# A change to a kernel

A Trainium2 kernel in raw Bass. Each change is traced through the code before it is run; then its result is given, and at the end why.

## The inputs

From the reference program:

~~~python
D_MODEL = 1024
BATCH = 1
SEQ = 256
DEPTH = 1
DIFF_HEADS = D_MODEL // 256
DIFF_QK_DIM = 64
DIFF_V_DIM = 2 * DIFF_QK_DIM
DIFF_WIDTH = DIFF_HEADS * DIFF_V_DIM
MOBA_HEADS = D_MODEL // 128
MOBA_HEAD_DIM = 64
MOBA_WIDTH = MOBA_HEADS * MOBA_HEAD_DIM
MOBA_BLOCK = 256
MOBA_TOPK = 3
MIX_WIDTH = DIFF_WIDTH + MOBA_WIDTH
Q_BLOCK = 128
DIFF_QK_COLS = DIFF_HEADS * 2 * DIFF_QK_DIM
IN_COLS = 2 * DIFF_QK_COLS + DIFF_WIDTH + 3 * MOBA_WIDTH
REL_BUCKETS = 32
REL_MAX_DIST = 128
N_BIAS_COLS = 2 * DIFF_HEADS + MOBA_HEADS
PEER_HEADS = 8
PEER_NKEYS = 128
PEER_N_EXPERTS = PEER_NKEYS * PEER_NKEYS
PEER_KEY_DIM = 128
PEER_TOPK = 16
PEER_CHUNK = 128
NORM_EPS = 1e-6
NEG_INF = -1e30
kernel_name = 'hymba_diffattn_moba_peer_block'
_drawn_inputs = setup_inputs
def setup_inputs(seed: int = 0) -> dict:
    key = jax.random.key(seed)
    ks = jax.random.split(key, 18)
    D = D_MODEL
    f32 = jnp.float32
    nrm = lambda k, shape, s: jax.random.normal(k, shape, f32) * s
    return {
        'x': nrm(ks[0], (BATCH, SEQ, D), 1.0),
        'c': nrm(ks[1], (BATCH, D), 1.0),
        'rel_bias': nrm(ks[2], (REL_BUCKETS, N_BIAS_COLS), 0.5),
        'w_ada': nrm(ks[3], (DEPTH, D, 6 * D), D ** -0.5),
        'b_ada': nrm(ks[4], (DEPTH, 6 * D), 0.02),
        'norm1_g': 1.0 + nrm(ks[5], (DEPTH, D), 0.05),
        'w_in': nrm(ks[6], (DEPTH, D, IN_COLS), D ** -0.5),
        'diff_lambda': nrm(ks[7], (DEPTH, 4, DIFF_QK_DIM), 0.1),
        'diff_subln_g': 1.0 + nrm(ks[8], (DEPTH, DIFF_V_DIM), 0.05),
        'w_out': nrm(ks[9], (DEPTH, MIX_WIDTH, D), MIX_WIDTH ** -0.5),
        'norm2_g': 1.0 + nrm(ks[10], (DEPTH, D), 0.05),
        'peer_wq': nrm(ks[11], (DEPTH, D, PEER_HEADS * 2 * PEER_KEY_DIM), D ** -0.5),
        'peer_keys': nrm(ks[12], (DEPTH, PEER_HEADS, 2, PEER_NKEYS, PEER_KEY_DIM), PEER_KEY_DIM ** -0.5),
        'peer_u': nrm(ks[13], (DEPTH, PEER_N_EXPERTS, D), D ** -0.5),
        'peer_v': nrm(ks[14], (DEPTH, PEER_N_EXPERTS, D), PEER_HEADS ** -0.5),
        'final_g': 1.0 + nrm(ks[15], (D,), 0.05),
    }
def setup_inputs(seed=0):
    import zlib
    import numpy as np
    out = dict(_drawn_inputs(seed))
    spreads = {}
    factors = {}
    for name, (base, spread) in spreads.items():
        noise = np.random.default_rng([zlib.crc32(name.encode()), seed]).standard_normal(out[name].shape)
        drawn = base * np.exp(spread * noise) if base else spread * noise
        out[name] = __import__('jax').numpy.asarray(drawn.astype(out[name].dtype))
    for name, factor in factors.items():
        out[name] = (out[name] * factor).astype(out[name].dtype)
    return out
~~~

## The kernel

This version passes the check below. Parts that the changes do not touch are left out, as marked.

~~~python
from contextlib import ExitStack
import concourse.bass as bass
from concourse import mybir
P = 128
D = 1024
SEQ = 256
DC = D // P
TT = SEQ // P
DIFF_HEADS = 4
MOBA_HEADS = 8
DH = 64
GW = 256
MAPS = 2 * DIFF_HEADS + MOBA_HEADS
# ... lines 14 to 16 left out
HEADS = 8
TOPK = 16
# ... lines 19 to 21 left out
BLOCKS = 128
# ... lines 23 to 30 left out
LAST = 4
# ... lines 32 to 38 left out
GQ = GT // PT
NG = SEQ // GT
GP = 2
GATE_SCALE = 2.0 ** 14
G2_LOAD = 82
G2_SUM = 84
# ... lines 45 to 50 stand in the diff
LOG_BUCKETS = [16, 19, 21, 24, 27, 31, 35, 40, 46, 52, 59, 67, 77, 87, 99, 113]
PIECE = DC * D
ALU = mybir.AluOpType
ACT = mybir.ActivationFunctionType
AX = mybir.AxisListType
F32 = mybir.dt.float32
# ... lines 57 to 63 left out
def hybrid_peer_layer(nc, x, c_col, c_row, rel_t, w_mod, w_gate, cols, b_row, lam, final_g,
                      w_in, w_out, wq, keys_t, u_t, v_b, out):
    base = (nc.sbuf_base + 31) // 32 * 32
    with ExitStack() as ctx:
# ... lines 68 to 70 left out
        def sem(name):
            return ctx.enter_context(nc.semaphore(name))
        R = [0, PIECE, 2 * PIECE, 3 * PIECE, 4 * PIECE]
# ... lines 74 to 110 left out
        part = at("part", R[2] + 1280, [P, 2, HEADS, TOPK])
# ... lines 112 to 114 left out
        final_gb = at("final_gb", 0, [P, D])
        end_junk = at("end_junk", 1024, [P, TT, D])
        end_high = at("end_high", 8192, [P, D], F32R)
        end_split = at("end_split", 9216, [P, 2, SEQ], F32R)
        peer = at("peer", 4096, [P, TT, D])
# ... lines 120 to 133 left out
        xs = at("xs", X0, [P, TT, D])
        bias = at("bias", M0, [P, MAPS, SEQ])
# ... lines 136 to 147 left out
        g2b = at("g2b", G20, [P, D])
# ... lines 149 to 167 left out
        sq = sm("sq", [P, 4, TT])
        rstd = sm("rstd", [P, 3, TT])
        sq_cols = sm("sq_cols", [P, TT, D // GW])
# ... lines 171 to 178 left out
        eps_col = sq[:, 3, 0:1]
# ... lines 180 to 183 left out
        banks = ctx.enter_context(nc.psum_tensor("banks", [P, 8, 512], F32))
        bank = [banks[:, n, :] for n in range(8)]
        scratch = nc.dram_tensor("bias_table", [MAPS, TABLE], F32, kind="Internal")
        c_in, small_in, lam_sem, rel_in, g1row_in, g2row_in, fin_in = map(
            sem, ("c_in", "small_in", "lam_sem", "rel_in", "g1row_in", "g2row_in", "fin_in"))
        x_in = [sem(f"x_in{t}") for t in range(TT)]
        shift_in = [sem(f"shift_in{c}") for c in range(DC)]
        scale_in = [sem(f"scale_in{c}") for c in range(DC)]
        win0_in = [sem(f"win0_in{c}") for c in range(DC)]
        win1a_in = [sem(f"win1a_in{c}") for c in range(DC)]
        names = ("win1b", "win2", "g1a", "g1b", "sc2a", "sc2b", "sh2a", "wo", "wq0", "wq1", "keys")
        loaded = {n: sem(f"loaded_{n}") for n in names}
        raw_full = [sem(f"raw_full{n}") for n in range(RAW)]
        table_built, table_out, out_done = map(sem, ("table_built", "table_out", "out_done"))
        bias_in = [sem(f"bias_in{n}") for n in range(2)]
        const_ready, ones_ready, pool_step = map(sem, ("const_ready", "ones_ready", "pool_step"))
        cact_ready, squared, rooted, lam_exp, lam_ready = map(
            sem, ("cact_ready", "squared", "rooted", "lam_exp", "lam_ready"))
        v_step = sem("v_step")
        ada_step, sc2_read, sh2_read = map(sem, ("ada_step", "sc2_read", "sh2_read"))
        line_ready, line_spread = map(sem, ("line_ready", "line_spread"))
        crow_in, crow_ready, sc1_ready, sh1_ready, mod_ready = map(
            sem, ("crow_in", "crow_ready", "sc1_ready", "sh1_ready", "mod_ready"))
        var_ready, acc_ready, rows_ready, rows_read = map(sem, ("var_ready", "acc_ready", "rows_ready", "rows_read"))
        row_high = {n: sem(f"{n}_row_high") for n in ("win0", "win1a")}
        row_low = {n: sem(f"{n}_row_low") for n in ("win0", "win1a")}
        hh_high, hh_low, step_ready, step_low = map(sem, ("hh_high", "hh_low", "step_ready", "step_low"))
        chunk_done = sem("chunk_done")
        rstd_ready, xn_ready = map(sem, ("rstd_ready", "xn_ready"))
        xT_ready, hT_ready, proj_out = map(sem, ("xT_ready", "hT_ready", "proj_out"))
        group_high, out_low, query_low, group_done = map(
            sem, ("group_high", "out_low", "query_low", "group_done"))
        scores_ready, logits_ready, max_ready, exp_done, attn_ready = map(
            sem, ("scores_ready", "logits_ready", "max_ready", "exp_done", "attn_ready"))
        pT_ready, pT_out, pv_done, pv_out, head_sq, nat_ready = map(
            sem, ("pT_ready", "pT_out", "pv_done", "pv_out", "head_sq", "nat_ready"))
        mixT_ready, mix_high, mix_split, x1_ready = map(sem, ("mixT_ready", "mix_high", "mix_split", "x1_ready"))
        first_rows_done, second_left, second_right = map(sem, ("first_rows_done", "second_left", "second_right"))
        x2T_ready, h2T_even, h2T_odd, h2_high, h2_split = map(
            sem, ("x2T_ready", "h2T_even", "h2T_odd", "h2_high", "h2_split"))
        q_out, q_corr, q_sum, s_ready, s_out = map(sem, ("q_out", "q_corr", "q_sum", "s_ready", "s_out"))
        gate_max, gate_exp, chosen_ready, cT_ready, cT_out = map(
            sem, ("gate_max", "gate_exp", "chosen_ready", "cT_ready", "cT_out"))
        high_ready, pool_low, vector_low, block_used, act_out, late_act = map(
# ... lines 228 to 235 stand in the diff
        N_IN, N_OUT = 12, 4
        WO, WQ = N_IN, N_IN + N_OUT
        GIVES = [(kind, n * (GW if kind == "v" else 2)) for n in range(4) for kind in "qkv"]
        STEPS = [(g, e, quarter) for g in range(WHOLE, N_IN) for e in range(2) for quarter in range(4)]
        FIRST = 4
# ... lines 241 to 258 left out
        def high_at(n):
            return end_high[:, :] if n == STREAM - 1 else hi_t[:, n % HI, :]
        def split_at(j):
            return end_split[:, :, :] if j == BLOCKS - 1 else wsplit[:, j % WS]
# ... lines 263 to 279 left out
        def _(sp):
            def load(name, dst, src):
                sp.dma_start(dst[:, :, :], src).then_inc(loaded[name], 16)
            sp.dma_start(xs[:, 0, :], x[0:P, :]).then_inc(x_in[0], 16)
            sp.dma_start(c_line[:, :], c_row).then_inc(crow_in, 16)
            sp.dma_start(ccol[:, :], c_col).then_inc(c_in, 16)
            sp.dma_start(xs[:, 1, :], x[P:2 * P, :]).then_inc(x_in[1], 16)
            def load_mod(c):
                sp.dma_start(sh1_w[:, c, :], w_mod[0][:, c, :]).then_inc(shift_in[c], 16)
                sp.dma_start(sc1_w[:, c, :], w_mod[1][:, c, :]).then_inc(scale_in[c], 16)
            def load_win(c):
                sp.dma_start(full["win0"][:, c, :], w_in[0][:, c, :]).then_inc(win0_in[c], 16)
                sp.dma_start(full["win1a"][:, c, :], w_in[1][:, c, 0:D // 2]).then_inc(win1a_in[c], 16)
            def load_bias(kind):
                m = kind * UNITS // 2
                sp.dma_start(bias[:, m:m + MAPS // 2, :],
# ... lines 296 to 306 left out
            sp.dma_start(lam_in[:, :], lam.broadcast_to([P, 4 * DH])).then_inc(lam_sem, 16)
            sp.wait_ge(sc1_ready, DC)
            load("win1b", full["win1b"], w_in[1][:, :, D // 2:D])
            sp.wait_ge(table_out, 16)
            load_bias(0)
            sp.wait_ge(sh1_ready, DC)
# ... lines 313 to 315 left out
            sp.wait_ge(group_done, WHOLE)
            load("sc2b", sc2_w[1], w_mod[3][:, DC // 2:DC, :])
            sp.wait_ge(group_done, HALVED[-1] + 1)
            for n in range(2):
                load("g1" + "ab"[n], g1_w[n], w_gate[0][:, n * DC // 2:(n + 1) * DC // 2, :])
            sp.dma_start(g1b[:, :], b_row[0:1, :].broadcast_to([P, D])).then_inc(g1row_in, 16)
            sp.dma_start(g2b[:, :], b_row[1:2, :].broadcast_to([P, D])).then_inc(g2row_in, 16)
            sp.wait_ge(sc2_read, DC // 2)
            load("sh2a", sh2_full, w_mod[2])
            sp.wait_ge(acc_ready, 1)
            load("wo", full["wo"], w_out)
            sp.wait_ge(group_done, N_IN)
            load("wq0", full["wq0"], wq[0])
            sp.wait_ge(logits_ready, UNITS)
            load("keys", keys, keys_t)
            sp.wait_ge(sh2_read, DC)
            load("wq1", full["wq1"], wq[1])
            sp.wait_ge(h2_split, DC // 2)
            for n in range(STREAM):
                if n >= RAW:
                    sp.wait_ge(block_used, n - RAW + 1)
                sp.dma_start(raw[n % RAW][:, :], u_t[n] if n < BLOCKS else v_b[n - BLOCKS]
                             ).then_inc(raw_full[n % RAW], 16)
                if 0 <= n - BLOCKS - G2_LOAD < DC:
                    c = n - BLOCKS - G2_LOAD
                    sp.dma_start(g2_w[:, c, :], w_gate[1][:, c, :]).then_inc(shift_in[c], 16)
# ... lines 342 to 357 stand in the diff
            nc.gpsimd.iota(iota[:, :], [[1, P]], base=0, channel_multiplier=0,
                           allow_small_or_imprecise_dtypes=True).then_inc(const_ready, 1)
            nc.gpsimd.memset(ident[:, :], 0.0).then_inc(pool_step, 1)
            pool.wait_ge(pool_step, 1)
            nc.gpsimd.affine_select(out=ident[:, :], in_=ident[:, :], compare_op=ALU.not_equal, fill=1.0,
                                    base=0, pattern=[[-1, P]], channel_multiplier=1).then_inc(const_ready, 1)
            pool.dma_start(small_cols[:, :], cols).then_inc(small_in, 16)
# ... lines 365 to 372 left out
                                      ).then_inc(table_built, 1)
            pool.wait_ge(table_built, 2 + len(LOG_BUCKETS))
            pool.dma_start(scratch.ap(), table[:, :]).then_inc(table_out, 16)
            for n in range(POOL_LOW):
                if n in SORT_LOW:
                    continue
# ... lines 379 to 384 stand in the diff
                sc.wait_ge(ones_ready, 1)
                nc.scalar.activation(warm[:, n:n + 1], ones[:, 0:1], func)
            sc.wait_ge(crow_in, 16)
            nc.scalar.activation(c_line[:, :], c_line[:, :], ACT.Silu).then_inc(line_ready, 1)
            sc.wait_ge(c_in, 16)
            nc.scalar.activation(cact[:, :], ccol[:, :], ACT.Silu).then_inc(cact_ready, 1)
            warm_table(2, ACT.Sqrt)
            sc.wait_ge(x_in[0], 16)
            nc.scalar.activation(nat[:, 0, :], xs[:, 0, :], ACT.Square, accum_out=sq[:, 0, 0:1]).then_inc(squared, 1)
            sc.wait_ge(line_spread, 1)
            nc.scalar.activation(crow[:, 0:512], bank[0], ACT.Copy).then_inc(crow_ready, 1)
            sc.wait_ge(var_ready, 1)
            nc.scalar.activation(rstd[:, 0, :], sq[:, 0, :], ACT.Sqrt).then_inc(rooted, 1)
            sc.wait_ge(rstd_ready, 1)
            sc.wait_ge(squared, 1)
            for half in range(2):
                cols = slice(half * 512, (half + 1) * 512)
                for t in range(TT):
                    last = nc.scalar.activation(nat[:, t, cols], xs[:, t, cols], ACT.Copy, scale=rstd[:, 0, t:t + 1])
                last.then_inc(xn_ready, 1)
            def high_group(w):
# ... lines 406 to 408 left out
                nc.scalar.activation(high_slot(w)[:, :, :], full[name][:, :, col:col + GW], ACT.Copy
                                     ).then_inc(group_high, 1)
            def high_columns(dst, a, b, nth, place, src_ready, even, odd, done):
# ... lines 412 to 415 left out
                nc.scalar.activation(hT[:, c, :], bank[n][:, col:col + SEQ], ACT.Identity, scale=a[:, 0, c:c + 1],
                                     bias=a[:, 1, c:c + 1]).then_inc(even, 1)
                sc.wait_ge(even, b + 1)
                sc.wait_ge(odd, b + 1)
                nc.scalar.activation(dst[:, 0, c:c + 2, :], hT[:, c:c + 2, :], ACT.Copy).then_inc(done, 1)
            def proj_copy(g):
# ... lines 422 to 424 left out
                if kind == "v":
# ... lines 426 to 428 left out
                    nc.scalar.activation(v[:, :, n:n + GW], src.rearrange("p (t n) -> p t n", t=TT), ACT.Copy
                                         ).then_inc(proj_out, 1)
                else:
                    n += PAIRS if kind == "k" else 0
                    nc.scalar.activation(qk[:, n:n + 2, :].rearrange("p a s -> p (a s)"), src, ACT.Copy,
                                         scale=QK_SCALE if kind == "q" else 1.0).then_inc(proj_out, 1)
            def step_part(n):
# ... lines 436 to 438 left out
                nc.scalar.activation(step_high[n][:, :, :], full[name][:, :, col:col + GW], ACT.Copy
                                     ).then_inc(step_ready, 1)
            def exps(a):
# ... lines 442 to 445 left out
                for m in range(2):
                    nc.scalar.activation(prob[:, a % 2, m, 0:nk], logit[:, a % 2, m, 0:nk], ACT.Exp,
                                         bias=nmax[:, a, m:m + 1], accum_out=psum_[:, a, m:m + 1]
                                         ).then_inc(exp_done, 1)
            def pT_copy(a):
# ... lines 451 to 455 left out
                nc.scalar.activation(probT[:, a % 2, 0:n, :].rearrange("p n q -> p (n q)"),
                                     bank[pT_bank(a)][:, 0:n * P], ACT.Copy).then_inc(pT_out, 1)
            def mix_high_part(b):
                sc.wait_ge(mixT_ready, 2 * b + 2)
                nc.scalar.activation(hh[:, 0, 2 * b:2 * b + 2, :], bank[b].rearrange("p (c s) -> p c s", c=2),
                                     ACT.Copy, scale=sub08[:, 0:1] if 2 * b < DIFF_HEADS else 1.0).then_inc(mix_high, 1)
            for c in range(DC):
# ... lines 463 to 465 left out
                nc.scalar.activation(hT[:, c, :], bank[n][:, col:col + SEQ], ACT.Identity, scale=a1[:, 0, c:c + 1],
                                     bias=a1[:, 1, c:c + 1]).then_inc(hT_ready, 1)
                sc.wait_ge(hT_ready, c + 1)
                nc.scalar.activation(hh[:, 0, c, :], hT[:, c, :], ACT.Copy).then_inc(hh_high, 1)
                for name, landed in (("win0", win0_in), ("win1a", win1a_in)):
                    if c >= SPLIT[name]:
# ... lines 472 to 474 left out
                        nc.scalar.activation(first_high[name][c % 2][:, :], full[name][:, c, :], ACT.Copy
# ... lines 476 to 482 left out
            for a in range(UNITS):
# ... lines 484 to 492 left out
                if a == 8:
                    sc.wait_ge(pv_done, 8)
                    nc.scalar.activation(diff_out[:, :, :], banks[:, 6:8, :], ACT.Copy).then_inc(pv_out, 1)
                    sc.wait_ge(pv_out, 1)
                if a in (8, 9):
                    for h in range((a - 8) * DIFF_HEADS, (a - 7) * DIFF_HEADS):
                        nc.scalar.activation(head_junk[:, h, :], diff_out[:, h // DIFF_HEADS, h % DIFF_HEADS * P:(h % DIFF_HEADS + 1) * P],
                                             ACT.Square, accum_out=hsq[:, h:h + 1]).then_inc(head_sq, 1)
                if a == 10:
                    sc.wait_ge(var_ready, 2)
                    nc.scalar.activation(hrs[:, :], hsq[:, :], ACT.Sqrt).then_inc(rooted, 1)
# ... lines 504 to 509 left out
            warm_table(3, ACT.Sqrt)
# ... lines 511 to 516 left out
            for t in range(TT):
                nc.scalar.activation(nat[:, t, 0:D - GW], xs[:, t, 0:D - GW], ACT.Square, scale=D ** -0.5,
                                     accum_out=sq_cols[:, t, 0:1]).then_inc(squared, 1)
            sc.wait_ge(var_ready, 3)
            nc.scalar.activation(rstd[:, 1, 0:1], sq[:, 1, 0:1], ACT.Sqrt, bias=eps_col).then_inc(rooted, 1)
            sc.wait_ge(rstd_ready, 2)
            sc.wait_ge(squared, 1 + TT)
            nc.scalar.activation(nat[:, 0, :], xs[:, 0, :], ACT.Copy, scale=rstd[:, 1, 0:1]).then_inc(xn_ready, 1)
            sc.wait_ge(var_ready, 4)
            nc.scalar.activation(rstd[:, 1, 1:2], sq[:, 1, 1:2], ACT.Sqrt, bias=eps_col).then_inc(rooted, 1)
            sc.wait_ge(rstd_ready, 3)
            nc.scalar.activation(nat[:, 1, D // 2:D], xs[:, 1, D // 2:D], ACT.Copy, scale=rstd[:, 1, 1:2]
# ... lines 529 to 532 left out
            for g in range(LISTS // 2):
                sc.wait_ge(group_done, WQ + g + 1)
                if g < 2:
                    nc.scalar.activation(qT[:, 2 * g:2 * g + 2, :].rearrange("p a s -> p (a s)"), bank[4 + g],
                                         ACT.Copy).then_inc(q_out, 1)
                else:
# ... lines 539 to 541 left out
                    nc.scalar.activation(corr[:, g % 2, :, :], banks[:, b:b + 2, SEQ:2 * SEQ], ACT.Copy
# ... lines 543 to 546 left out
            def high(n):
# ... lines 548 to 554 left out
                nc.scalar.activation(high_at(n), raw[n % RAW][:, :], ACT.Copy).then_inc(high_ready, 1)
            for g in range(TT * LISTS // 4):
                t, l = g % 2, 4 * (g // 2)
                sc.wait_ge(s_ready, g + 1)
                nc.scalar.activation(score[:, t, l:l + 4, :].rearrange("p l n -> p (l n)"), bank[s_bank(g)],
                                     ACT.Copy).then_inc(s_out, 1)
# ... lines 561 to 574 left out
            def keep_gates(g):
                n = GATE_AT + 2 * g + 1
                sc.wait_ge(gates_used, g + 1)
                nc.scalar.activation(act[:, n:BLOCKS, g * GT:(g + 1) * GT],
                                     g_banks(g).rearrange("p b (k j) -> p j (b k)", j=BLOCKS)[:, n:BLOCKS, :],
                                     ACT.Copy).then_inc(gates_out, 1)
            def whigh(j):
# ... lines 582 to 587 left out
                nc.scalar.activation(split_at(j)[:, 0, :], act[:, j, :], ACT.Copy).then_inc(wh_ready, 1)
# ... lines 589 to 598 left out
                        nc.scalar.activation(gate[:, t, :, :], gate[:, t, :, :], ACT.Exp).then_inc(gate_exp, 1)
                if n + 1 >= BLOCKS and n + 1 < STREAM:
                    whigh(n + 1 - BLOCKS)
            warm_table(1, ACT.Sqrt)
            sc.wait_ge(x2_ready, 1)
            nc.scalar.activation(end_junk[:, 0, :], xs[:, 0, :], ACT.Square, scale=D ** -0.5,
# ... lines 605 to 622 stand in the diff
                for c in chunks:
                    for t in range(TT):
                        b, col = place(c)
                        dst, here = bank[b][:, col + t * P:col + (t + 1) * P], src[:, t, c * P:(c + 1) * P]
                        if scaled:
                            last = nc.tensor.matmul(dst, here, diag[:, t, :], start=True, stop=True)
# ... lines 629 to 633 left out
            def query_high(w, dst, e, chunks, first, parts=(0, 1)):
                high, out = high_slot(w), dst[:, e * 256:(e + 1) * 256]
                for c in chunks:
                    for part in parts:
                        nc.tensor.matmul(out, high[:, c, e * P:(e + 1) * P], h2r[:, part, c, :],
                                         start=(first and c == 0 and part == 0), stop=False, skip_group_check=True)
            def query_lows(w, dst):
                name, col = GROUPS[w]
                low = low_of[name]
                for e in range(2):
                    pe.wait_ge(query_low, 2 * (w - WQ) + 1 + e)
                    for c in range(DC):
                        last = nc.tensor.matmul(dst[:, e * 256:(e + 1) * 256], low[:, c, col + e * P:col + (e + 1) * P],
                                                h2r[:, 0, c, :], start=False, stop=(c == DC - 1), skip_group_check=True)
                last.then_inc(group_done, 1)
            def query_wide(w, g):
                high, (name, col) = high_slot(w), GROUPS[w]
                pe.wait_ge(group_high, w - WO + 1)
                for e in range(2):
                    both = bank[query_banks(g) + e].rearrange("p (k s) -> p k s", k=2)
                    for c in range(DC):
                        nc.tensor.matmul(both, high[:, c, e * P:(e + 1) * P], h2r[:, :, c, :], start=(c == 0), stop=False,
                                         skip_group_check=True)
                for e in range(2):
                    pe.wait_ge(query_low, 2 * g + 1 + e)
                    for c in range(DC):
                        last = nc.tensor.matmul(bank[query_banks(g) + e][:, 0:SEQ],
                                                low_of[name][:, c, col + e * P:col + (e + 1) * P], h2r[:, 0, c, :],
                                                start=False, stop=(c == DC - 1), skip_group_check=True)
# ... lines 663 to 665 left out
            def out_high(g, e, chunks):
                high = high_slot(WO + g)
                out, here = out_place(g, e), slice(e * P, (e + 1) * P)
                for c in chunks:
                    for part in range(2):
                        nc.tensor.matmul(out, hh[:, part, c, here], high[:, c, :],
                                         start=((e == 0 or g == N_OUT - 1) and c == 0 and part == 0), stop=False,
                                         skip_group_check=True)
# ... lines 674 to 677 left out
            def out_low_half(g, e):
                name, col = GROUPS[WO + g]
                low = low_of[name]
                out, here = out_place(g, e), slice(e * P, (e + 1) * P)
                for c in range(DC):
                    last = nc.tensor.matmul(out, hh[:, 0, c, here], low[:, c, col:col + GW],
                                            start=False, stop=(c == DC - 1), skip_group_check=True)
# ... lines 685 to 695 left out
            def plain(g, e, chunks, dst, first, final):
                name, col = GROUPS[g]
                out = dst[:, e * 256:(e + 1) * 256]
                for c in chunks:
                    if GIVES[g][0] == "v":
                        last = nc.tensor.matmul(out, hT[:, c, e * P:(e + 1) * P], full[name][:, c, col:col + GW],
                                                start=(first and c == 0 and e == 0), stop=(c == DC - 1),
                                                skip_group_check=True)
                    else:
                        last = nc.tensor.matmul(out, full[name][:, c, col + e * P:col + (e + 1) * P], hT[:, c, :],
                                                start=(first and c == 0 and e == 0), stop=(c == DC - 1),
                                                skip_group_check=True)
# ... lines 708 to 710 left out
            def halved_step(g, e, quarter):
                n = HALVED.index(g)
                name, col = GROUPS[g]
                out, part_of = bank[3][:, e * 256:(e + 1) * 256], slice(e * P, (e + 1) * P)
# ... lines 715 to 722 left out
                for c in chunks:
                    for part in range(2):
                        if tokens:
                            nc.tensor.matmul(out, hh[:, part, c, part_of], high[:, c, :],
                                             start=(e == 0 and c == 0 and part == 0), stop=False, skip_group_check=True)
                        else:
                            nc.tensor.matmul(out, high[:, c, part_of], hh[:, part, c, :],
# ... lines 730 to 749 left out
            def in_halves(g, e, c):
                name, col = GROUPS[g]
                out = bank[whole_bank(g)][:, e * 256:(e + 1) * 256]
                high, low, cols = first_high[name][c % 2], low_of[name][:, c, :], slice(col + e * P, col + (e + 1) * P)
                if e == 0:
                    pe.wait_ge(row_high[name], c - SPLIT[name] + 1)
                if GIVES[g][0] == "v":
                    here = slice(e * P, (e + 1) * P)
                    for part in range(2):
                        nc.tensor.matmul(out, hh[:, part, c, here], high[:, col:col + GW], start=False, stop=False,
                                         skip_group_check=True)
                    pe.wait_ge(row_low[name], c - SPLIT[name] + 1)
                    last = nc.tensor.matmul(out, hh[:, 0, c, here], low[:, col:col + GW], start=False, stop=(c == DC - 1),
                                            skip_group_check=True)
                else:
                    for part in range(2):
                        nc.tensor.matmul(out, high[:, cols], hh[:, part, c, :], start=False, stop=False,
                                         skip_group_check=True)
                    pe.wait_ge(row_low[name], c - SPLIT[name] + 1)
                    last = nc.tensor.matmul(out, low[:, cols], hh[:, 0, c, :], start=False, stop=(c == DC - 1),
                                            skip_group_check=True)
# ... lines 771 to 912 left out
            for b in range(DC // 2):
                for part in range(2):
                    pe.wait_ge(h2_split if part else h2_high, b + 1)
                    for g in range(2):
                        for e in range(2):
                            query_high(WQ + g, bank[4 + g], e, range(2 * b, 2 * b + 2), e == 0, (part,))
# ... lines 919 to 969 left out
            def v_high(j, t):
                n = BLOCKS + j
                for e in range(2):
                    for half in range(2):
                        nc.tensor.matmul(bank[2 * t + half][:, :], split_at(j)[:, e, t * P:(t + 1) * P],
                                         high_at(n)[:, half * 512:half * 512 + 512],
                                         start=(j == 0 and e == 0), stop=False, skip_group_check=True)
            def v_low(j, t):
                n = BLOCKS + j
                for half in range(2):
                    last = nc.tensor.matmul(bank[2 * t + half][:, :], split_at(j)[:, 0, t * P:(t + 1) * P],
                                            lo_t[n % RAW][:, half * 512:half * 512 + 512],
                                            start=False, stop=(j == BLOCKS - 1), skip_group_check=True)
                return last
            def v_ready(j):
                pe.wait_ge(high_ready, BLOCKS + j + 1)
                pe.wait_ge(wh_ready, j + 1)
                pe.wait_ge(wl_ready, j + 1)
            def v_block(j):
                v_ready(j)
                for t in range(TT):
                    v_high(j, t)
                low_ready(BLOCKS + j)
# ... lines 993 to 1005 stand in the diff
            for n in range(BLOCKS):
                if n == TURN_AT:
                    pe.wait_ge(chosen_ready, 1)
                    for t in range(TT):
                        for k in range(3):
# ... lines 1011 to 1017 left out
            for j in range(BLOCKS - LAST):
                v_block(j)
                if j == G2_ROW:
                    pe.wait_ge(acc_ready, 2)
                    pe.wait_ge(act_out, BLOCKS)
                    for half in range(2):
                        last = mod_row(acc_g2, half, bank[4 + half])
                    last.then_inc(rows_ready, 1)
            for j in range(BLOCKS - LAST, BLOCKS):
# ... lines 1027 to 1037 stand in the diff
            steps = [0]
            ada_steps = [0]
            def link(ins):
                steps[0] += 1
                ins.then_inc(v_step, 1)
                ve.wait_ge(v_step, steps[0])
            def add_chunk(dst, w, c, done=None):
                if c == 0:
                    ins = nc.vector.tensor_scalar(dst[:, :], w, cact[:, 0:1], None, ALU.mult)
                else:
                    ve.wait_ge(ada_step, ada_steps[0])
                    ins = nc.vector.scalar_tensor_tensor(out=dst[:, :], in0=w, scalar=cact[:, c:c + 1],
                                                         in1=dst[:, :], op0=ALU.mult, op1=ALU.add)
# ... lines 1051 to 1055 left out
            def mod_chunk(w, a, kind, col, c):
                return nc.vector.tensor_tensor_reduce(out=w[:, c, :], in0=w[:, c, :], in1=crow[:, :], scale=1.0,
                                                      scalar=bcol[:, col, c:c + 1], op0=ALU.mult, op1=ALU.add,
                                                      accum_out=a[:, kind, c:c + 1])
# ... lines 1060 to 1068 left out
            def mod2(name, w, kind, chunks, done):
                for c in chunks:
                    if c == 0 or (name == "sc2" and c == DC // 2):
                        ve.wait_ge(loaded[name + "ab"[c // (DC // 2)]], 16)
                    nc.vector.tensor_tensor_reduce(out=w[c // (DC // 2)][:, c % (DC // 2), :],
                                                   in0=w[c // (DC // 2)][:, c % (DC // 2), :], in1=crow[:, :], scale=1.0,
                                                   scalar=bcol[:, kind + 2, c:c + 1], op0=ALU.mult, op1=ALU.add,
                                                   accum_out=a2[:, kind, c:c + 1]).then_inc(done, 1)
            def modulate(a, n, c):
                nc.vector.scalar_tensor_tensor(out=a[:, 0, c], in0=a[:, 0, c], scalar=1.0, in1=gain[:, n, c],
                                               op0=ALU.add, op1=ALU.mult).then_inc(mod_ready, 1)
            def odd_chunk(a, b, nth, place, src_ready, odd):
# ... lines 1081 to 1084 left out
                nc.vector.tensor_scalar(hT[:, c, :], bank[n][:, col:col + SEQ], a[:, 0, c:c + 1], a[:, 1, c:c + 1],
                                        ALU.mult, ALU.add).then_inc(odd, 1)
            def rest(dst, b, high, done):
                two = slice(2 * b, 2 * b + 2)
# ... lines 1089 to 1092 left out
            nc.vector.memset(eps_col, EPS)
            ve.wait_ge(x_in[1], 16)
            link(nc.vector.tensor_tensor_reduce(out=nat[:, 1, :], in0=xs[:, 1, :], in1=xs[:, 1, :], scale=1.0,
                                                scalar=0.0, op0=ALU.mult, op1=ALU.add, accum_out=sq[:, 0, 1:2]))
            ve.wait_ge(squared, 1)
            nc.vector.tensor_scalar(sq[:, 0, :], sq[:, 0, :], 1.0 / D, EPS, ALU.mult, ALU.add
                                    ).then_inc(var_ready, 1)
            ve.wait_ge(line_spread, 2)
            nc.vector.tensor_copy(crow[:, 512:D], bank[1]).then_inc(crow_ready, 1)
            ve.wait_ge(rooted, 1)
            nc.vector.reciprocal(rstd[:, 0, :], rstd[:, 0, :]).then_inc(rstd_ready, 1)
            def mod_columns(c):
# ... lines 1105 to 1110 left out
                modulate(a1, 0, slice(c, c + 1))
# ... lines 1112 to 1135 left out
            def step_rest(n):
                name, col = GROUPS[HALVED[n]]
                ve.wait_ge(step_ready, n + 1)
                for e in range(2):
                    cols = slice(col + e * P, col + (e + 1) * P)
                    nc.vector.tensor_tensor(low_of[name][:, :, cols], full[name][:, :, cols],
# ... lines 1142 to 1144 left out
            for n in range(2):
                nc.vector.tensor_tensor_reduce(out=lam_t[:, n, :], in0=lam_in[:, 2 * n * DH:(2 * n + 1) * DH],
                                               in1=lam_in[:, (2 * n + 1) * DH:(2 * n + 2) * DH], scale=1.0,
                                               scalar=0.0, op0=ALU.mult, op1=ALU.add,
                                               accum_out=lsum[:, n:n + 1]).then_inc(lam_ready, 1)
# ... lines 1150 to 1153 left out
            def logits(a):
# ... lines 1155 to 1163 left out
                nc.vector.tensor_tensor(logit[:, a % 2, :, 0:nk], banks[:, b0:b0 + 2, 0:nk],
                                        bias[:, m0:m0 + 2, 0:nk][:, :, ::-1], ALU.add).then_inc(logits_ready, 1)
# ... lines 1166 to 1168 left out
            def combine(a):
# ... lines 1170 to 1176 left out
                nc.vector.scalar_tensor_tensor(out=prob[:, a % 2, 0, 0:nk], in0=prob[:, a % 2, 0, 0:nk],
                                               scalar=rsum[:, a, 0:1], in1=prob[:, a % 2, 1, 0:nk],
                                               op0=ALU.mult, op1=ALU.add).then_inc(attn_ready, 1)
# ... lines 1180 to 1189 left out
            for a in range(UNITS):
# ... lines 1191 to 1198 left out
                if a == 10:
                    ve.wait_ge(head_sq, TT * DIFF_HEADS)
                    nc.vector.tensor_scalar(hsq[:, :], hsq[:, :], 1.0 / P, EPS, ALU.mult, ALU.add
                                            ).then_inc(var_ready, 1)
                if a in (LATE, LATE + 1):
                    half = a - LATE
                    cols = slice(half * 512, (half + 1) * 512)
                    ve.wait_ge(rows_ready, half + 1)
                    ve.wait_ge(g1row_in, 16)
                    nc.vector.tensor_tensor(g1b[:, cols], bank[3], g1b[:, cols], ALU.add).then_inc(rows_read, 1)
                if a == LATE + 1:
                    ve.wait_ge(rooted, 2)
# ... lines 1211 to 1228 left out
            def moba_rows(t):
# ... lines 1230 to 1235 left out
                nc.vector.tensor_tensor(nat[:, t, 512:D].rearrange("p (n h d) -> p n h d", n=2, d=DH),
                                        bank[6 + t].rearrange("p (n h d) -> p n h d", n=2, d=DH),
                                        spread(inv, 3, DH), ALU.mult).then_inc(nat_ready, 1)
# ... lines 1239 to 1243 left out
            def low_part(w, e, done):
                name, col = GROUPS[w]
                cols = slice(col + e[0] * P, col + e[1] * P)
# ... lines 1247 to 1249 left out
            def residual(g):
                cols = slice(g * GW, (g + 1) * GW)
# ... lines 1252 to 1266 left out
            def last_residual(t):
                cols = slice(D - GW, D)
# ... lines 1269 to 1274 left out
                nc.vector.tensor_tensor(xs[:, t, cols], xs[:, t, cols], nat[:, t, cols], ALU.add).then_inc(x1_ready, 1)
                ve.wait_ge(x1_ready, N_OUT + t)
                ve.wait_ge(squared, 1 + TT)
                nc.vector.tensor_tensor_reduce(out=nat[:, t, cols], in0=xs[:, t, cols], in1=xs[:, t, cols],
                                               scale=1.0 / D, scalar=sq_cols[:, t, 0:1], op0=ALU.mult, op1=ALU.add,
                                               accum_out=sq[:, 1, t:t + 1]).then_inc(var_ready, 1)
            last_residual(0)
            mod2("sh2", sh2_w, 1, range(6, 7), sh2_read)
            ve.wait_ge(rooted, 3)
            nc.vector.reciprocal(rstd[:, 1, 0:1], rstd[:, 1, 0:1]).then_inc(rstd_ready, 1)
# ... lines 1285 to 1288 left out
            ve.wait_ge(rooted, 4)
            nc.vector.reciprocal(rstd[:, 1, 1:2], rstd[:, 1, 1:2]).then_inc(rstd_ready, 1)
            ve.wait_ge(rstd_ready, 3)
# ... lines 1292 to 1301 left out
            def query_sum(g):
                b = query_banks(g)
                ve.wait_ge(q_corr, g - 1)
                nc.vector.tensor_tensor(qT[:, 2 * g:2 * g + 2, :], banks[:, b:b + 2, 0:SEQ], corr[:, g % 2, :, :],
                                        ALU.add).then_inc(q_sum, 1)
# ... lines 1307 to 1312 left out
            def second_gate():
# ... lines 1314 to 1316 left out
                nc.vector.tensor_scalar(g2b[:, :], g2b[:, :], 1.0 / GATE_SCALE, None, ALU.mult).then_inc(rows_read, 1)
# ... lines 1318 to 1333 left out
            for t in range(TT):
# ... lines 1335 to 1338 left out
                link(nc.vector.tensor_copy(top_i[:, :, :], top_iu[:, :, :]))
                halves_v = top_v[:, :, :].rearrange("p (h two) k -> p two h k", two=2)
                halves_i = top_i[:, :, :].rearrange("p (h two) k -> p two h k", two=2)
                link(nc.vector.tensor_tensor(cand[:, :, :, :], spread(halves_v[:, 0], 3, TOPK),
                                             spread(halves_v[:, 1], 2, TOPK), ALU.add))
# ... lines 1344 to 1350 left out
                link(nc.vector.tensor_scalar(part_u[:, 1, :, :], best_iu[:, :, :], TOPK - 1, None,
                                             ALU.bitwise_and))
                link(nc.vector.tensor_copy(part[:, :, :, :], part_u[:, :, :, :]))
                for half in range(2):
                    place = spread(spread(iota[:, 0:TOPK], 1, TOPK), 1, HEADS)
                    link(nc.vector.tensor_tensor(hit[:, :, :, :], spread(part[:, half], 3, TOPK), place,
                                                 ALU.is_equal))
                    link(nc.vector.tensor_tensor(hit[:, :, :, :], hit[:, :, :, :],
                                                 spread(halves_i[:, half], 2, TOPK), ALU.mult))
                    link(nc.vector.tensor_reduce(chosen[:, t, half, :], hit[:, :, :, :], AX.X, ALU.add))
# ... lines 1361 to 1363 left out
            link(nc.vector.tensor_reduce(gsum[:, :, :], gate[:, :, :, :], AX.X, ALU.add))
            link(nc.vector.tensor_scalar(gsum[:, :, :], gsum[:, :, :], 1.0 / GATE_SCALE, None, ALU.mult))
            link(nc.vector.reciprocal(gsum[:, :, :], gsum[:, :, :]))
            nc.vector.tensor_tensor(chosen[:, :, 2, :].rearrange("p t (h k) -> p t h k", k=TOPK),
                                    gate[:, :, :, :], spread(gsum[:, :, :], 3, TOPK), ALU.mult
                                    ).then_inc(chosen_ready, 1)
            def onehots(g):
# ... lines 1371 to 1379 left out
                for e in range(GP):
                    last = nc.vector.tensor_tensor(oh2g[:, e, :, :, :], oh2[:, :, :, :], rows(part_h[:, e, :]), ALU.mult)
                last.then_inc(onehot_ready, 1)
            def gate_acts(g):
# ... lines 1384 to 1387 left out
                toks = slice(g * GT, (g + 1) * GT)
                nc.vector.tensor_tensor(act[:, 0:n, toks], src[:, 0:n, :], act[:, 0:n, toks], ALU.mult
                                        ).then_inc(gates_used, 1)
            def late(n):
# ... lines 1392 to 1394 left out
                nc.vector.tensor_tensor(act[:, n, 0:before], gelu_out[:, n % 2, 0:before], act[:, n, 0:before], ALU.mult
                                        ).then_inc(late_act, 1)
            def wlow(j):
                ve.wait_ge(wh_ready, j + 1)
                nc.vector.tensor_tensor(split_at(j)[:, 1, :], act[:, j, :], split_at(j)[:, 0, :].bitcast(F32),
                                        ALU.subtract).then_inc(wl_ready, 1)
            low(POOL_LOW)
            low(POOL_LOW + 1)
            link(nc.vector.tensor_copy(iota_t[:, :, :, :], spread(spread(iota[:, :], 1, GQ), 3, PT)))
# ... lines 1404 to 1410 left out
            link(nc.vector.tensor_copy(part_h[:, 0, :], chosenT[:, 2, :]))
            link(nc.vector.tensor_tensor(part_h[:, 1, :], chosenT[:, 2, :], part_h[:, 0, :], ALU.subtract))
# ... lines 1413 to 1434 left out
                    second_gate()
            ve.wait_ge(wl_ready, BLOCKS)
            ve.wait_ge(rows_read, 3)
            def end_residual(t, cols, nth):
                ve.wait_ge(peer_ready, nth)
# ... lines 1440 to 1467 stand in the diff
    import concourse.bacc as bacc
    from concourse.bass_utils import run_bass_kernel_spmd
    def wide(w):
        w = np.asarray(w)
        return np.ascontiguousarray(w.reshape(DC, P, -1, D).transpose(2, 1, 0, 3))
# ... lines 1473 to 1480 left out
    rows = {
# ... lines 1482 to 1488 left out
        "cols": np.concatenate([column(b[[1, 0, 4, 3]]).reshape(P, -1), column(np.asarray(norm1_g)[0]),
# ... lines 1490 to 1506 left out
~~~

## The check

Each version is built for the chip and then run in the instruction-level simulator with its race detector on. The run must end, and the outputs must be finite and agree with the reference within bounds. A version can fail by a data race, a semaphore race, a deadlock, NaN or inf, wrong values, a read of memory that it has not written, or a refusal by the build. The simulator fills memory that was never written with NaN and refuses most reads of bytes that still belong to an earlier tile.

## Change 1, to the kernel above

~~~diff
--- before.py
+++ after.py
@@ -45,6 +45,7 @@
 G2_ROW = 104
 EPS = 1e-6
 MASKED = -1e30
+ENDS = [slice(0, 512), slice(512, 768), slice(768, 1024)]
 LAMBDA_INIT = 0.8 - 0.6
 QK_SCALE = DH ** -0.5
 TABLE = P - 1 + SEQ
@@ -228,8 +229,8 @@
             sem, ("high_ready", "pool_low", "vector_low", "block_used", "act_out", "late_act"))
         second_ready, onehot_ready, gates_ready, gates_used, gates_out = map(
             sem, ("second_ready", "onehot_ready", "gates_ready", "gates_used", "gates_out"))
-        wh_ready, wl_ready, peer_ready, x2_ready, final_ready, weighed, right_ready = map(
-            sem, ("wh_ready", "wl_ready", "peer_ready", "x2_ready", "final_ready", "weighed", "right_ready"))
+        wh_ready, wl_ready, peer_ready, x2_ready, final_ready, weighed, first_weighed, first_final = map(
+            sem, ("wh_ready", "wl_ready", "peer_ready", "x2_ready", "final_ready", "weighed", "first_weighed", "first_final"))
         block = ctx.enter_context(nc.Block())
         GROUPS = [(n, col) for n in ("win0", "win1a", "win1b", "win2", "wo", "wq0", "wq1")
                   for col in range(0, wide_of[n], GW)]
@@ -342,16 +343,15 @@
             sp.wait_ge(wl_ready, BLOCKS)
             sp.wait_ge(wh_ready, BLOCKS)
             sp.dma_start(final_gb[:, :], final_g.broadcast_to([P, D])).then_inc(fin_in, 16)
-            sp.wait_ge(final_ready, 1)
-            sp.dma_start(out[0:P, :], xs[:, 0, :]).then_inc(out_done, 16)
             for half in range(2):
                 part = slice(half * 512, (half + 1) * 512)
-                if half:
-                    sp.wait_ge(right_ready, 1)
-                else:
-                    sp.wait_ge(final_ready, 2)
+                sp.wait_ge(first_final, 1 + half)
+                sp.dma_start(out[0:P, part], xs[:, 0, part]).then_inc(out_done, 16)
+            for half in range(2):
+                part = slice(half * 512, (half + 1) * 512)
+                sp.wait_ge(final_ready, 1 + half)
                 sp.dma_start(out[P:2 * P, part], xs[:, 1, part]).then_inc(out_done, 16)
-            sp.wait_ge(out_done, 48)
+            sp.wait_ge(out_done, 64)
         @block.gpsimd
         def _(pool):
             pool.dma_start(rel[:, :], rel_t).then_inc(rel_in, 16)
@@ -379,6 +379,9 @@
                 pool.wait_ge(high_ready, n + 1)
                 nc.gpsimd.tensor_tensor(lo_t[n % RAW][:, :], raw[n % RAW][:, :], hi_t[:, n % HI, :].bitcast(F32),
                                         ALU.subtract).then_inc(pool_low, 1)
+            pool.wait_ge(x2_ready, 1)
+            pool.wait_ge(fin_in, 16)
+            nc.gpsimd.tensor_tensor(peer[:, 0, :], xs[:, 0, :], final_gb[:, :], ALU.mult).then_inc(first_weighed, 1)
         @block.scalar
         def _(sc):
             def warm_table(n, func):
@@ -605,18 +608,25 @@
                                  accum_out=sq_cols[:, 0, 0:1]).then_inc(squared, 1)
             sc.wait_ge(squared, 1 + TT + 1)
             nc.scalar.activation(rstd[:, 2, 0:1], sq_cols[:, 0, 0:1], ACT.Sqrt, bias=eps_col).then_inc(rooted, 1)
-            for half in range(2):
+            def last_square(n, cols):
+                sc.wait_ge(x2_ready, 2 + n)
+                nc.scalar.activation(end_junk[:, 1, cols], xs[:, 1, cols], ACT.Square, scale=D ** -0.5,
+                                     accum_out=sq_cols[:, 1, n:n + 1]).then_inc(squared, 1)
+            def first_scale(half):
                 cols = slice(half * 512, (half + 1) * 512)
-                sc.wait_ge(x2_ready, 2 + half)
-                nc.scalar.activation(end_junk[:, 1, cols], xs[:, 1, cols], ACT.Square, scale=D ** -0.5,
-                                     accum_out=sq_cols[:, 1, half:half + 1]).then_inc(squared, 1)
-            sc.wait_ge(squared, 1 + TT + 3)
+                nc.scalar.activation(xs[:, 0, cols], peer[:, 0, cols], ACT.Copy, scale=rstd[:, 2, 0:1]
+                                     ).then_inc(first_final, 1)
+            last_square(0, ENDS[0])
+            last_square(1, ENDS[1])
+            sc.wait_ge(first_weighed, 1)
+            sc.wait_ge(rstd_ready, 4)
+            sc.wait_ge(squared, 1 + TT + 1)
+            first_scale(0)
+            last_square(2, ENDS[2])
+            sc.wait_ge(squared, 1 + TT + 4)
             sc.wait_ge(var_ready, 5)
-            nc.scalar.activation(rstd[:, 2, 1:2], sq_cols[:, 1, 1:2], ACT.Sqrt, bias=sq[:, 2, 1:2]).then_inc(rooted, 1)
-            sc.wait_ge(rstd_ready, 4)
-            sc.wait_ge(weighed, 1)
-            nc.scalar.activation(xs[:, 1, D // 2:D], peer[:, 1, D // 2:D], ACT.Copy, scale=rstd[:, 2, 1:2]
-                                 ).then_inc(right_ready, 1)
+            nc.scalar.activation(rstd[:, 2, 1:2], sq_cols[:, 1, 2:3], ACT.Sqrt, bias=sq[:, 2, 1:2]).then_inc(rooted, 1)
+            first_scale(1)
         @block.tensor
         def _(pe):
             def to_columns(src, done, chunks, place, scaled=False):
@@ -993,13 +1003,15 @@
                 for t in range(TT):
                     last = v_low(j, t)
                 last.then_inc(block_used, 1)
-            def v_part(j, t, half):
+            def v_part(j, t, cols):
                 n = BLOCKS + j
-                cols = slice(half * 512, (half + 1) * 512)
+                apart = t == 1 and cols.start == 768
+                out = bank[6][:, 0:256] if apart else bank[2 * t + cols.start // 512][:, cols.start % 512:cols.start % 512 + cols.stop - cols.start]
                 for e in range(2):
-                    nc.tensor.matmul(bank[2 * t + half][:, :], split_at(j)[:, e, t * P:(t + 1) * P],
-                                     high_at(n)[:, cols], start=False, stop=False, skip_group_check=True)
-                return nc.tensor.matmul(bank[2 * t + half][:, :], split_at(j)[:, 0, t * P:(t + 1) * P],
+                    nc.tensor.matmul(out, split_at(j)[:, e, t * P:(t + 1) * P],
+                                     high_at(n)[:, cols], start=(apart and j == BLOCKS - LAST and e == 0), stop=False,
+                                     skip_group_check=True)
+                return nc.tensor.matmul(out, split_at(j)[:, 0, t * P:(t + 1) * P],
                                         lo_t[n % RAW][:, cols], start=False, stop=(j == BLOCKS - 1),
                                         skip_group_check=True)
             pe.wait_ge(s_out, 6)
@@ -1027,11 +1039,11 @@
                 v_ready(j)
                 low_ready(BLOCKS + j)
                 for half in range(2):
-                    last = v_part(j, 0, half)
+                    last = v_part(j, 0, slice(half * 512, (half + 1) * 512))
             last.then_inc(peer_ready, 1)
-            for half in range(2):
+            for cols in ENDS:
                 for j in range(BLOCKS - LAST, BLOCKS):
-                    last = v_part(j, 1, half)
+                    last = v_part(j, 1, cols)
                 last.then_inc(peer_ready, 1)
         @block.vector
         def _(ve):
@@ -1440,28 +1452,29 @@
                 src = banks[:, 2 * t:2 * t + 2, :].rearrange("p b n -> p (b n)")[:, cols]
                 link(nc.vector.tensor_tensor(peer[:, t, cols], src, g2b[:, cols], ALU.mult))
                 nc.vector.tensor_tensor(xs[:, t, cols], xs[:, t, cols], peer[:, t, cols], ALU.add).then_inc(x2_ready, 1)
-            def end_scale(t, cols):
-                nc.vector.scalar_tensor_tensor(out=xs[:, t, cols], in0=xs[:, t, cols], scalar=rstd[:, 2, t:t + 1],
-                                               in1=final_gb[:, cols], op0=ALU.mult, op1=ALU.mult).then_inc(final_ready, 1)
-            whole, halves2 = slice(0, D), (slice(0, D // 2), slice(D // 2, D))
-            end_residual(0, whole, 1)
-            end_residual(1, halves2[0], 2)
+            end_residual(0, slice(0, D), 1)
+            end_residual(1, ENDS[0], 2)
             ve.wait_ge(rooted, 5)
-            link(nc.vector.reciprocal(rstd[:, 2, 0:1], rstd[:, 2, 0:1]))
+            nc.vector.reciprocal(rstd[:, 2, 0:1], rstd[:, 2, 0:1]).then_inc(rstd_ready, 1)
+            end_residual(1, slice(512, 1024), 3)
+            ve.wait_ge(squared, 1 + TT + 3)
+            nc.vector.scalar_tensor_tensor(out=sq[:, 2, 1:2], in0=sq_cols[:, 1, 0:1], scalar=EPS, in1=sq_cols[:, 1, 1:2],
+                                           op0=ALU.add, op1=ALU.add).then_inc(var_ready, 1)
+            ve.wait_ge(peer_ready, 4)
+            link(nc.vector.tensor_tensor(peer[:, 1, ENDS[2]], bank[6][:, 0:256], g2b[:, ENDS[2]], ALU.mult))
+            ve.wait_ge(x2_ready, 3)
+            nc.vector.tensor_tensor(xs[:, 1, ENDS[2]], xs[:, 1, ENDS[2]], peer[:, 1, ENDS[2]], ALU.add).then_inc(x2_ready, 1)
+            ve.wait_ge(x2_ready, 4)
             ve.wait_ge(fin_in, 16)
-            end_scale(0, whole)
-            ve.wait_ge(squared, 1 + TT + 2)
-            nc.vector.tensor_scalar(sq[:, 2, 1:2], sq_cols[:, 1, 0:1], EPS, None, ALU.add).then_inc(var_ready, 1)
-            end_residual(1, halves2[1], 3)
-            ve.wait_ge(x2_ready, 3)
             nc.vector.tensor_tensor(peer[:, 1, :], xs[:, 1, :], final_gb[:, :], ALU.mult).then_inc(weighed, 1)
             ve.wait_ge(rooted, 6)
             nc.vector.reciprocal(rstd[:, 2, 1:2], rstd[:, 2, 1:2]).then_inc(rstd_ready, 1)
-            ve.wait_ge(rstd_ready, 4)
+            ve.wait_ge(rstd_ready, 5)
             ve.wait_ge(weighed, 1)
-            ve.wait_ge(squared, 1 + TT + 3)
-            nc.vector.tensor_scalar(xs[:, 1, 0:D // 2], peer[:, 1, 0:D // 2], rstd[:, 2, 1:2], None, ALU.mult
-                                    ).then_inc(final_ready, 1)
+            for half in range(2):
+                cols = slice(half * 512, (half + 1) * 512)
+                nc.vector.tensor_scalar(xs[:, 1, cols], peer[:, 1, cols], rstd[:, 2, 1:2], None, ALU.mult
+                                        ).then_inc(final_ready, 1)
 def kernel(x, c, rel_bias, w_ada, b_ada, norm1_g, w_in, diff_lambda, diff_subln_g,
            w_out, norm2_g, peer_wq, peer_keys, peer_u, peer_v, final_g):
     import numpy as np
~~~

### Trace

1. The hunks in order.
 - `ENDS`: three column slices, 0:512, 512:768 and 768:1024.
 - Semaphores: `right_ready` goes; `first_weighed` and `first_final` come, one more in all.
 - sync: four half-row output DMAs on `first_final` and `final_ready`; the final wait rises from 48 to 64.
 - gpsimd: a new product writes `peer[:, 0, :]` from `xs[:, 0, :]` and `final_gb`.
 - scalar: three squares of tile 1, the scaling of tile 0 in two halves, and a Sqrt on `sq_cols[:, 1, 2:3]`.
 - tensor: `v_part` takes columns; tile 1's 768:1024 goes to `bank[6][:, 0:256]` for the last four blocks; `peer_ready` gets four increments.
 - vector: the closing sequence is reordered, with `sq[:, 2, 1:2]` from two columns and an extra add from bank 6.

2. `v_part` addresses. For t=0 the calls pass 0:512 and 512:1024, giving `bank[0][:, 0:512]` and `bank[1][:, 0:512]`; `apart` is false. For t=1: 0:512 gives bank 2 whole; 512:768 gives `bank[3][:, 0:256]`; 768:1024 gives `bank[6][:, 0:256]`. The output widths 512, 256 and 256 match `high_at(n)[:, cols]` and `lo_t[...][:, cols]`, and each stays within one 2 KiB bank.

3. Is the sum for 768:1024 complete? Blocks 0 to 123 accumulate through `v_high`/`v_low` into all of bank 3, columns 256:512 included. Blocks 124 to 127 put that part in bank 6. Vector adds bank 3 through `end_residual(1, slice(512, 1024), 3)`, then adds `bank[6][:, 0:256]` times `g2b[:, ENDS[2]]`. Both parts carry the same gate factor, so the total is that of one accumulation. Columns 256:512 of bank 3 never see `stop=True`, but these matmuls carry `skip_group_check=True`, and the Trainium skill's PSUM page says the last flag has no observable effect on hardware, and that hardware allows a synchronised read of a partial sum.

4. Accumulation bits in bank 6. The only `start` is j=124, e=0, the first matmul there. It clears the bank's bits and overwrites 256 columns; the next eleven matmuls (e=1 and low for 124, then three each for 125 to 127) add. Does the clear hurt another open group? The printed v accumulators are banks 0 to 3, and the gate row used `bank[4 + half]`, banks 4 and 5. Nothing printed is open in bank 6.

5. Earlier readers of bank 6. The u and gate phases may have used it through `g_banks` or activation banks; those definitions are left out. At j=104 PE waits `act_out` for BLOCKS. PE reaches bank 6 only after `v_ready(127)`, hence `wh_ready` 128 and `wl_ready` 128. `keep_gates` copies its banks into `act` after `gates_used`, and `whigh(j)` reads `act[:, j, :]`. The copied values feed the awaited splits, so evacuation comes before the new write as far as the printed dataflow shows. The wait lines inside `whigh` are left out.

6. PE against Vector by bank. After `peer_ready` 1 Vector reads banks 0 and 1 while PE writes bank 2. After 2, Vector reads bank 2 (columns 0:512 of the flattened pair 2,3) while PE writes bank 3. After 3, Vector reads bank 3 while PE writes bank 6. Bank 6 is read after `ve.wait_ge(peer_ready, 4)`, and increments number 1 + 3 = 4. The bank never coincides: had 768:1024 stayed in bank 3, the whole-half read after 3 would have collided; the `apart` branch prevents it.

7. Tile 0 on gpsimd. `pool.wait_ge(x2_ready, 1)` follows Vector's completed add, which read `peer[:, 0]` and wrote `xs[:, 0]`. `fin_in` 16 covers `final_gb`. The output is SBUF, so the engine's lack of a PSUM port is no matter. Vector then writes only `peer[:, 1]`. The bytes under `peer` were already taken by Vector's ordered write, so no older reader is exposed. Scalar's Square of `xs[:, 0]` alongside is read against read.

8. Tile 0 scaling. `first_scale(0)` overwrites `xs[:, 0, 0:512]` after `first_weighed` 1 (gpsimd finished reading), `rstd_ready` 4 and `squared` 4 (Scalar's own Square finished). `rstd_ready` counts: the first norm 1, second norm 2 and 3, the new reciprocal 4, the last 5. Vector's reciprocal waits `rooted` 5, the Sqrt of `rstd[:, 2, 0:1]`. `first_scale(1)` follows on the same engine with those waits already passed. The output DMAs read their halves after `first_final` 1 and 2.

9. Square counts. Earlier values are 1, then two for the second norm, 3; tile 0's final square makes 4. The new ones make 5, 6 and 7. `last_square(n)` waits `x2_ready` 2, 3, 4 for columns 0:512, 512:768 and 768:1024. `x2_ready` 3 is the add over 512:1024; 4 is the extra add. Does Scalar's second square overlap that extra add? It reads 512:768, the add writes 768:1024: disjoint. Index 2 in `sq_cols`, shape `[P, 2, 4]`, is in bounds.

10. Variance. Vector waits `squared` 6, then forms `(col0 + EPS) + col1` into `sq[:, 2, 1:2]` with `var_ready` 5: counts before are 1, 2, and the two `last_residual` at 3 and 4. Scalar waits `squared` 7 and `var_ready` 5, then takes `sqrt(col2 + sq[:, 2, 1])`. All three slices are scaled by D to the power -0.5, so this is the mean square plus EPS. An immediate scalar with two SBUF tensors is legal on Vector; all operands span 128 partitions from 0.

11. Vector hazards in the tail. The bank 6 product overwrites `peer[:, 1, 768:1024]`, read by the previous add. `squared` 6 requires Scalar to have seen `x2_ready` 3, the completion of that add, so the reuse is ordered. The product is linked, then `x2_ready` 3 is awaited and the add runs. `x2_ready` 4 precedes the multiply by `final_gb`, which overwrites `peer[:, 1]` after its last reader. The final write of `xs[:, 1]` waits `weighed` 1 and `rooted` 6. The removed `squared` wait is covered: the Sqrt behind `rooted` 6 comes after Scalar's `squared` 7. `rstd_ready` 5 covers the reciprocal.

12. Could the engines block in a ring? Vector needs `rooted` 5, which needs only `x2_ready` 1. It then produces `x2_ready` 3 without Scalar. Scalar finishes squares 5 and 6, then needs gpsimd (`x2_ready` 1 and `fin_in`) and `rstd_ready` 4, already issued before `x2_ready` 3. Vector produces `x2_ready` 4 from `squared` 6 and `peer_ready` 4. Scalar takes square 7 and `rooted` 6; Vector finishes. `fin_in` depends on sync's `wl_ready` and `wh_ready`, both complete before PE's block 127. No cycle.

13. Counts at the end. `first_final` reaches 2, `final_ready` 2, and four DMAs give `out_done` 64. The increments of `x2_ready`, `squared`, `rstd_ready` and `rooted` each come from one in-order engine, so no wait can be met by the wrong one. `right_ready` has no remaining printed use. One more semaphore is small growth.

14. Weighing. No fault was found. The riskiest new access is PE's write of bank 6 beside Vector's read of bank 3; the bank split and `ve.wait_ge(peer_ready, 4)` close it. The residual doubt is the hidden earlier use of bank 6, which the `wh_ready`/`wl_ready` chain should order. The forecast is a pass.

Verdict before the run: it passes the check (chance of passing: 88 in 100).

### Result

The version passed the check. It also gave the right result on a Trainium2 chip.

## Why change 1 passed

A near version failed with a data race:

~~~text
PsumBankConflict: PSUM bank conflict (core 0): DVE READ(banks) and the earlier PE WRITE(banks) both use PSUM bank 3, partitions 0-31, and nothing orders them: the earlier instruction is PE instruction #6184 and engine DVE is only synchronized with PE instructions through #6172.
Prior Instruction I-10226 :  PE Matmult out=[dt.float32@banks_set+1792:[[4096, 128], [1, 256]]] in=[dt.float32r@lo0_118_set+768:[[1024, 128], [1, 256]], dt.float32r@end_split_108_set+128:[[512, 128], [1, 128]]] start_tensor_calc=False stop_tensor_calc=True tile_size=(128, 128) tile_position=(0, 0)  update:S[peer_ready]++1
[cut]
~~~

From that version to this one:

~~~diff
--- before.py
+++ after.py
@@ -1006,8 +1006,10 @@
             def v_part(j, t, cols):
                 n = BLOCKS + j
-                out = bank[2 * t + cols.start // 512][:, cols.start % 512:cols.start % 512 + cols.stop - cols.start]
+                apart = t == 1 and cols.start == 768
+                out = bank[6][:, 0:256] if apart else bank[2 * t + cols.start // 512][:, cols.start % 512:cols.start % 512 + cols.stop - cols.start]
                 for e in range(2):
                     nc.tensor.matmul(out, split_at(j)[:, e, t * P:(t + 1) * P],
-                                     high_at(n)[:, cols], start=False, stop=False, skip_group_check=True)
+                                     high_at(n)[:, cols], start=(apart and j == BLOCKS - LAST and e == 0), stop=False,
+                                     skip_group_check=True)
                 return nc.tensor.matmul(out, split_at(j)[:, 0, t * P:(t + 1) * P],
                                         lo_t[n % RAW][:, cols], start=False, stop=(j == BLOCKS - 1),
@@ -1455,9 +1457,12 @@
             ve.wait_ge(rooted, 5)
             nc.vector.reciprocal(rstd[:, 2, 0:1], rstd[:, 2, 0:1]).then_inc(rstd_ready, 1)
-            end_residual(1, ENDS[1], 3)
+            end_residual(1, slice(512, 1024), 3)
             ve.wait_ge(squared, 1 + TT + 3)
             nc.vector.scalar_tensor_tensor(out=sq[:, 2, 1:2], in0=sq_cols[:, 1, 0:1], scalar=EPS, in1=sq_cols[:, 1, 1:2],
                                            op0=ALU.add, op1=ALU.add).then_inc(var_ready, 1)
-            end_residual(1, ENDS[2], 4)
+            ve.wait_ge(peer_ready, 4)
+            link(nc.vector.tensor_tensor(peer[:, 1, ENDS[2]], bank[6][:, 0:256], g2b[:, ENDS[2]], ALU.mult))
+            ve.wait_ge(x2_ready, 3)
+            nc.vector.tensor_tensor(xs[:, 1, ENDS[2]], xs[:, 1, ENDS[2]], peer[:, 1, ENDS[2]], ALU.add).then_inc(x2_ready, 1)
             ve.wait_ge(x2_ready, 4)
             ve.wait_ge(fin_in, 16)
~~~

The change splits the last half row of tile 1 so that Vector can add columns 512:768 while PE still works on 768:1024. Both ranges accumulate in bank 3, so the danger is PE writing that bank while Vector reads it. The line that keeps it right is `out = bank[6][:, 0:256] if apart else ...`: after the third `peer_ready`, PE writes only bank 6 and Vector reads only bank 3. `ve.wait_ge(peer_ready, 4)` then orders the bank 6 read behind PE's last matmul. The `start=(apart and j == BLOCKS - LAST and e == 0)` makes bank 6 begin fresh, and `end_residual(1, slice(512, 1024), 3)` picks up what blocks 0 to 123 left in bank 3.

The near version kept 768:1024 in bank 3 and ran `end_residual(1, ENDS[1], 3)` after the third increment. Its message names a PE matmul at `banks_set+1792` (3 x 512 + 256, so bank 3, column 256) that carries the `peer_ready` increment, against a DVE read of bank 3. Likely that read is the multiply in `end_residual(1, ENDS[1], 3)`. The columns are disjoint, but the rule, stated by the PSUM page and by the message, goes by bank and partitions, not by address.

The trace in hindsight. The forecast was right. Step 6 decided it: it paired each `peer_ready` value with the banks in use and named the collision that a shared bank 3 would bring, which is the near version's failure. Steps 3 and 4 rightly covered the split sum and the fresh start. Recounted: `peer_ready` 1 + 3 = 4, `squared` 7, `rstd_ready` 5, `x2_ready` 4, `out_done` 4 x 16 = 64. Step 5 rested on left-out lines (`g_banks` and the waits in `whigh`); the passing run settles that doubt for the simulator's race check, and the chip run gave the right result.

To carry over. When a reader is let in before an accumulation over one PSUM bank has ended, check by bank and not by column that the remaining matmuls write elsewhere, that the new bank's first matmul starts fresh, and that both partial sums are added.
